# Boundary between the output phases and the next norm: the last tile's scaled copy, the scale/add order on the Vector engine, and the spreading of the root rows

A Trainium2 kernel in raw Bass, reviewed for correctness before it was run.

## The reference

~~~python
import jax, jax.numpy as jnp
from jax import lax
import numpy as np
import math
D_MODEL = 1024
BATCH = 1
SEQ = 512
DEPTH = 1
CTX_LEN = 256
GRID_W = 64
RET_W = D_MODEL // 2
RET_HEADS = 4
RET_HEAD_DIM = RET_W // RET_HEADS
FOURIER_W = D_MODEL - RET_W
FOURIER_GROUPS = 4
FOURIER_GROUP_DIM = FOURIER_W // FOURIER_GROUPS
MIX_W = RET_W + FOURIER_W
IN_W = 4 * RET_W + FOURIER_W
D_FF = ((8 * D_MODEL // 3 + 127) // 128) * 128
CONV_WIDTH = 3
CHUNK = 128
ROPE_BASE = 10000.0
NORM_EPS = 1e-6
N_MOD = 6
def rms_norm(x, g):
    xf = x.astype(jnp.float32)
    xf = xf * lax.rsqrt(jnp.mean(xf * xf, axis=-1, keepdims=True) + NORM_EPS)
    return xf.astype(x.dtype) * g
def modulate(h, shift, scale):
    return h * (1 + scale) + shift
def adaln(cond, w, b):
    return jnp.split(jax.nn.silu(cond) @ w + b, N_MOD, axis=-1)
def split_heads(t):
    bsz, length, _ = t.shape
    return t.reshape(bsz, length, RET_HEADS, RET_HEAD_DIM).transpose(0, 2, 1, 3).astype(jnp.float32)
def axial_rope(length):
    t = jnp.arange(length)
    row = (t // GRID_W).astype(jnp.float32)
    col = (t % GRID_W).astype(jnp.float32)
    n_freq = RET_HEAD_DIM // 4
    freqs = ROPE_BASE ** (-jnp.arange(n_freq, dtype=jnp.float32) / n_freq)
    ang = jnp.concatenate([row[:, None] * freqs, col[:, None] * freqs], axis=-1)
    return jnp.cos(ang), jnp.sin(ang)
def apply_rope(t, cos, sin):
    half = RET_HEAD_DIM // 2
    t1, t2 = t[..., :half], t[..., half:]
    return jnp.concatenate([t1 * cos - t2 * sin, t1 * sin + t2 * cos], axis=-1)
def retention_scan(q, k, v, log_gamma, init_state, strict):
    bsz, heads, length, dk = q.shape
    dv = v.shape[-1]
    n_chunks = length // CHUNK
    pos = jnp.arange(CHUNK, dtype=jnp.float32)
    diff = pos[:, None] - pos[None, :]
    mask = diff > 0 if strict else diff >= 0
    dmask = jnp.where(mask[None], jnp.exp(jnp.where(mask, diff, 0.0)[None] * log_gamma[:, None, None]), 0.0)
    qc = q.reshape(bsz, heads, n_chunks, CHUNK, dk)
    kc = k.reshape(bsz, heads, n_chunks, CHUNK, dk)
    vc = v.reshape(bsz, heads, n_chunks, CHUNK, dv)
    scores = jnp.einsum('bhncd,bhnmd->bhncm', qc, kc) * dmask[:, None]
    intra = jnp.einsum('bhncm,bhnme->bhnce', scores, vc)
    zeta = jnp.exp((CHUNK - 1 - pos)[None, :] * log_gamma[:, None])
    xi = jnp.exp((pos + 1)[None, :] * log_gamma[:, None])
    kv = jnp.einsum('bhnmd,bhnme->nbhde', kc * zeta[None, :, None, :, None], vc)
    chunk_decay = jnp.exp(CHUNK * log_gamma)[None, :, None, None]
    def step(state, kv_i):
        return state * chunk_decay + kv_i, state
    _, prev = lax.scan(step, init_state, kv)
    cross = jnp.einsum('bhncd,nbhde->bhnce', qc * xi[None, :, None, :, None], prev)
    return (intra + cross).reshape(bsz, heads, length, dv)
def context_states(h_ctx, w_in, lg_f, lg_b):
    kv = h_ctx @ w_in[:, RET_W:3 * RET_W]
    k, v = jnp.split(kv, 2, axis=-1)
    k = split_heads(k) * RET_HEAD_DIM ** -0.5
    v = split_heads(v)
    length = k.shape[2]
    m = jnp.arange(length, dtype=jnp.float32)
    w_f = jnp.exp((length - 1 - m)[None, :] * lg_f[:, None])
    w_b = jnp.exp(m[None, :] * lg_b[:, None])
    s_f = jnp.einsum('bhld,hl,bhle->bhde', k, w_f, v)
    s_b = jnp.einsum('bhld,hl,bhle->bhde', k, w_b, v)
    return s_f, s_b
def fourier_mix(f):
    bsz, length, _ = f.shape
    fg = f.reshape(bsz, length, FOURIER_GROUPS, FOURIER_GROUP_DIM).astype(jnp.float32)
    out = jnp.fft.fft2(fg, axes=(1, 3), norm="ortho").real
    return out.reshape(bsz, length, FOURIER_W).astype(f.dtype)
def token_mixer(h, w_in, w_out, lg_f, lg_b, init_f, init_b, rope):
    proj = h @ w_in
    q, k, v, g, f = jnp.split(proj, [RET_W, 2 * RET_W, 3 * RET_W, 4 * RET_W], axis=-1)
    q = split_heads(q)
    k = split_heads(k) * RET_HEAD_DIM ** -0.5
    v = split_heads(v)
    if rope is not None:
        q = apply_rope(q, *rope)
        k = apply_rope(k, *rope)
    o_f = retention_scan(q, k, v, lg_f, init_f, strict=False)
    flip = lambda t: jnp.flip(t, axis=2)
    o_b = flip(retention_scan(flip(q), flip(k), flip(v), lg_b, init_b, strict=True))
    o = o_f + o_b
    o = o * lax.rsqrt(jnp.mean(o * o, axis=-1, keepdims=True) + NORM_EPS)
    bsz, length = h.shape[0], h.shape[1]
    o = o.transpose(0, 2, 1, 3).reshape(bsz, length, RET_W).astype(h.dtype)
    ret = o * jax.nn.silu(g)
    return jnp.concatenate([ret, fourier_mix(f)], axis=-1) @ w_out
def conv_ffn(h, w_up, conv_w, conv_b, w_down, rows):
    bsz, length, _ = h.shape
    u = (h @ w_up).reshape(bsz, rows, length // rows, 2 * D_FF)
    up = jnp.pad(u, ((0, 0), (0, 0), (1, 1), (0, 0)))
    u = up[:, :, :-2] * conv_w[0] + up[:, :, 1:-1] * conv_w[1] + up[:, :, 2:] * conv_w[2] + conv_b
    a, b = jnp.split(u.reshape(bsz, length, 2 * D_FF), 2, axis=-1)
    return (jax.nn.silu(a) * b) @ w_down
def first_inputs(seed: int = 0) -> dict:
    key = jax.random.key(seed)
    ks = jax.random.split(key, 20)
    nrm = lambda k, shape, s: jax.random.normal(k, shape, jnp.float32) * s
    base = 1.0 - 2.0 ** (-5.0 - jnp.arange(RET_HEADS, dtype=jnp.float32))
    logit = jnp.log(base / (1.0 - base))
    return {
        "x": nrm(ks[0], (BATCH, SEQ, D_MODEL), 1.0),
        "c": nrm(ks[1], (BATCH, D_MODEL), 1.0),
        "ctx": nrm(ks[2], (BATCH, CTX_LEN, D_MODEL), 1.0),
        "c_ctx": nrm(ks[3], (D_MODEL,), 1.0),
        "w_ada": nrm(ks[4], (DEPTH, D_MODEL, N_MOD * D_MODEL), D_MODEL ** -0.5),
        "b_ada": nrm(ks[5], (DEPTH, N_MOD * D_MODEL), 0.02),
        "g_mix_pre": 1.0 + nrm(ks[6], (DEPTH, D_MODEL), 0.05),
        "g_mix_post": 1.0 + nrm(ks[7], (DEPTH, D_MODEL), 0.05),
        "g_ffn_pre": 1.0 + nrm(ks[8], (DEPTH, D_MODEL), 0.05),
        "g_ffn_post": 1.0 + nrm(ks[9], (DEPTH, D_MODEL), 0.05),
        "w_in": nrm(ks[10], (DEPTH, D_MODEL, IN_W), D_MODEL ** -0.5),
        "ret_decay_fwd": logit[None] + nrm(ks[11], (DEPTH, RET_HEADS), 0.1),
        "ret_decay_bwd": logit[None] + nrm(ks[12], (DEPTH, RET_HEADS), 0.1),
        "w_out": nrm(ks[13], (DEPTH, MIX_W, D_MODEL), MIX_W ** -0.5),
        "w_up": nrm(ks[14], (DEPTH, D_MODEL, 2 * D_FF), D_MODEL ** -0.5),
        "conv_w": nrm(ks[15], (DEPTH, CONV_WIDTH, 2 * D_FF), CONV_WIDTH ** -0.5),
        "conv_b": nrm(ks[16], (DEPTH, 2 * D_FF), 0.02),
        "w_down": nrm(ks[17], (DEPTH, D_FF, D_MODEL), D_FF ** -0.5),
    }
def first_block(x, c, ctx, c_ctx, w_ada, b_ada, g_mix_pre, g_mix_post, g_ffn_pre, g_ffn_post,
              w_in, ret_decay_fwd, ret_decay_bwd, w_out, w_up, conv_w, conv_b, w_down):
    seq_len = x.shape[1]
    rows = seq_len // GRID_W
    rope = axial_rope(seq_len)
    ctx_s = ctx
    for layer in range(DEPTH):
        lg_f = jax.nn.log_sigmoid(ret_decay_fwd[layer].astype(jnp.float32))
        lg_b = jax.nn.log_sigmoid(ret_decay_bwd[layer].astype(jnp.float32))
        sh_a, sc_a, gt_a, sh_f, sc_f, gt_f = [m[:, None, :] for m in adaln(c, w_ada[layer], b_ada[layer])]
        csh_a, csc_a, cgt_a, csh_f, csc_f, cgt_f = adaln(c_ctx, w_ada[layer], b_ada[layer])
        h_ctx = modulate(rms_norm(ctx_s, g_mix_pre[layer]), csh_a, csc_a)
        s_f, s_b = context_states(h_ctx, w_in[layer], lg_f, lg_b)
        h_lat = modulate(rms_norm(x, g_mix_pre[layer]), sh_a, sc_a)
        mix = token_mixer(h_lat, w_in[layer], w_out[layer], lg_f, lg_b, s_f, s_b, rope)
        x = x + gt_a * rms_norm(mix, g_mix_post[layer])
        h_ffn = modulate(rms_norm(x, g_ffn_pre[layer]), sh_f, sc_f)
        ffn = conv_ffn(h_ffn, w_up[layer], conv_w[layer], conv_b[layer], w_down[layer], rows)
        x = x + gt_f * rms_norm(ffn, g_ffn_post[layer])
        if layer + 1 < DEPTH:
            zero = jnp.zeros_like(s_f)
            mix_c = token_mixer(h_ctx, w_in[layer], w_out[layer], lg_f, lg_b, zero, zero, None)
            ctx_s = ctx_s + cgt_a * rms_norm(mix_c, g_mix_post[layer])
            h_cffn = modulate(rms_norm(ctx_s, g_ffn_pre[layer]), csh_f, csc_f)
            ffn_c = conv_ffn(h_cffn, w_up[layer], conv_w[layer], conv_b[layer], w_down[layer], 1)
            ctx_s = ctx_s + cgt_f * rms_norm(ffn_c, g_ffn_post[layer])
    return x
CONV_WIDTH_2 = D_MODEL // 2
CONV_KERNEL = 31
N_HEADS = 8
HEAD_DIM = 64
ATT_WIDTH = N_HEADS * HEAD_DIM
N_BRANCH = 2
D_FF_2 = -(-8 * D_MODEL // (3 * 256)) * 256
IN_COLS = 2 * CONV_WIDTH_2 + 3 * ATT_WIDTH + N_BRANCH * D_MODEL
Q_BLOCK = 128
EPS = 1e-6
def rmsnorm(x, g):
    xf = x.astype(jnp.float32)
    y = xf * lax.rsqrt(jnp.mean(xf * xf, axis=-1, keepdims=True) + EPS)
    return (y * g.astype(jnp.float32)).astype(x.dtype)
def layernorm(x, g, b):
    xf = x.astype(jnp.float32)
    mu = jnp.mean(xf, axis=-1, keepdims=True)
    xc = xf - mu
    y = xc * lax.rsqrt(jnp.mean(xc * xc, axis=-1, keepdims=True) + EPS)
    return (y * g.astype(jnp.float32) + b.astype(jnp.float32)).astype(x.dtype)
def causal_depthwise_conv(u, w, b):
    ch = u.shape[-1]
    y = lax.conv_general_dilated(
        u, w[:, None, :].astype(u.dtype), window_strides=(1,), padding=[(CONV_KERNEL - 1, 0)],
        dimension_numbers=("NWC", "WIO", "NWC"), feature_group_count=ch)
    return y + b
def stick_breaking_attention(q, k, v):
    s_len = q.shape[1]
    scale = 1.0 / math.sqrt(q.shape[-1])
    qf = q.astype(jnp.float32) * scale
    kf = k.astype(jnp.float32)
    vf = v.astype(jnp.float32)
    outs = []
    for start in range(0, s_len, Q_BLOCK):
        end = start + Q_BLOCK
        z = jnp.einsum("bqhd,bkhd->bhqk", qf[:, start:end], kf[:, :end])
        t_idx = start + jnp.arange(Q_BLOCK)[:, None]
        s_idx = jnp.arange(end)[None, :]
        causal = s_idx < t_idx
        log_keep = jnp.where(causal, jax.nn.log_sigmoid(-z), 0.0)
        log_after = lax.cumsum(log_keep, axis=3, reverse=True) - log_keep
        a = jnp.where(causal, jnp.exp(jax.nn.log_sigmoid(z) + log_after), 0.0)
        outs.append(jnp.einsum("bhqk,bkhd->bqhd", a, vf[:, :end]))
    return jnp.concatenate(outs, axis=1).astype(q.dtype)
def hybrid_mixer(h, w_in, conv_w, conv_b, conv_ln_g, conv_ln_b, w_conv_out, w_att_out, w_o):
    b, s, _ = h.shape
    proj = h @ w_in
    glu_in, qkv, gates = jnp.split(proj, [2 * CONV_WIDTH_2, 2 * CONV_WIDTH_2 + 3 * ATT_WIDTH], axis=-1)
    u_val, u_gate = jnp.split(glu_in, 2, axis=-1)
    u = u_val * jax.nn.sigmoid(u_gate)
    u = causal_depthwise_conv(u, conv_w, conv_b)
    u = jax.nn.silu(layernorm(u, conv_ln_g, conv_ln_b))
    y_conv = u @ w_conv_out
    qkv = qkv.reshape(b, s, 3, N_HEADS, HEAD_DIM)
    o = stick_breaking_attention(qkv[:, :, 0], qkv[:, :, 1], qkv[:, :, 2])
    y_att = o.reshape(b, s, ATT_WIDTH) @ w_att_out
    g_conv, g_att = jnp.split(gates, 2, axis=-1)
    merged = jax.nn.sigmoid(g_conv) * y_conv + jax.nn.sigmoid(g_att) * y_att
    return merged @ w_o
def swiglu_ffn(h, w_ffn_in, w_ffn_out):
    gate, up = jnp.split(h @ w_ffn_in, 2, axis=-1)
    return (jax.nn.silu(gate) * up) @ w_ffn_out
def _normal(k, shape, scale):
    return jax.random.normal(k, shape, jnp.float32) * scale
def second_inputs(seed: int = 0) -> dict:
    key = jax.random.key(seed)
    ks = jax.random.split(key, 20)
    D = D_MODEL
    return {
        "x": _normal(ks[0], (BATCH, SEQ, D), 1.0),
        "c": _normal(ks[1], (BATCH, D), 1.0),
        "ada_w": _normal(ks[2], (DEPTH, D, 6 * D), D ** -0.5),
        "ada_b": _normal(ks[3], (DEPTH, 6 * D), 0.02),
        "pre_mix_g": 1.0 + _normal(ks[4], (DEPTH, D), 0.02),
        "post_mix_g": 1.0 + _normal(ks[5], (DEPTH, D), 0.02),
        "pre_ffn_g": 1.0 + _normal(ks[6], (DEPTH, D), 0.02),
        "post_ffn_g": 1.0 + _normal(ks[7], (DEPTH, D), 0.02),
        "w_in": _normal(ks[8], (DEPTH, D, IN_COLS), D ** -0.5),
        "conv_w": _normal(ks[9], (DEPTH, CONV_KERNEL, CONV_WIDTH_2), CONV_KERNEL ** -0.5),
        "conv_b": _normal(ks[10], (DEPTH, CONV_WIDTH_2), 0.02),
        "conv_ln_g": 1.0 + _normal(ks[11], (DEPTH, CONV_WIDTH_2), 0.02),
        "conv_ln_b": _normal(ks[12], (DEPTH, CONV_WIDTH_2), 0.02),
        "w_conv_out": _normal(ks[13], (DEPTH, CONV_WIDTH_2, D), CONV_WIDTH_2 ** -0.5),
        "w_att_out": _normal(ks[14], (DEPTH, ATT_WIDTH, D), ATT_WIDTH ** -0.5),
        "w_o": _normal(ks[15], (DEPTH, D, D), D ** -0.5),
        "w_ffn_in": _normal(ks[16], (DEPTH, D, 2 * D_FF_2), D ** -0.5),
        "w_ffn_out": _normal(ks[17], (DEPTH, D_FF_2, D), D_FF_2 ** -0.5),
    }
def second_block(x, c, ada_w, ada_b, pre_mix_g, post_mix_g, pre_ffn_g, post_ffn_g, w_in, conv_w, conv_b,
              conv_ln_g, conv_ln_b, w_conv_out, w_att_out, w_o, w_ffn_in, w_ffn_out):
    c_act = jax.nn.silu(c)
    for l in range(DEPTH):
        mod = c_act @ ada_w[l] + ada_b[l]
        sh1, sc1, ga1, sh2, sc2, ga2 = [m[:, None, :] for m in jnp.split(mod, 6, axis=-1)]
        h = rmsnorm(x, pre_mix_g[l]) * (1.0 + sc1) + sh1
        y = hybrid_mixer(h, w_in[l], conv_w[l], conv_b[l], conv_ln_g[l], conv_ln_b[l],
                         w_conv_out[l], w_att_out[l], w_o[l])
        x = x + ga1 * rmsnorm(y, post_mix_g[l])
        h = rmsnorm(x, pre_ffn_g[l]) * (1.0 + sc2) + sh2
        y = swiglu_ffn(h, w_ffn_in[l], w_ffn_out[l])
        x = x + ga2 * rmsnorm(y, post_ffn_g[l])
    return x
def setup_inputs(seed=0):
    out = dict(first_inputs(seed))
    for name, value in second_inputs(seed + 1).items():
        if name != "x":
            out[name + "_2"] = value
    return out
def reference(
    x, c, ctx, c_ctx, w_ada, b_ada, g_mix_pre, g_mix_post, g_ffn_pre, g_ffn_post, w_in,
    ret_decay_fwd, ret_decay_bwd, w_out, w_up, conv_w, conv_b, w_down, c_2, ada_w_2, ada_b_2,
    pre_mix_g_2, post_mix_g_2, pre_ffn_g_2, post_ffn_g_2, w_in_2, conv_w_2, conv_b_2,
    conv_ln_g_2, conv_ln_b_2, w_conv_out_2, w_att_out_2, w_o_2, w_ffn_in_2, w_ffn_out_2,
):
    x = first_block(
        x, c, ctx, c_ctx, w_ada, b_ada, g_mix_pre, g_mix_post, g_ffn_pre, g_ffn_post, w_in,
        ret_decay_fwd, ret_decay_bwd, w_out, w_up, conv_w, conv_b, w_down,
    )
    return second_block(
        x, c_2, ada_w_2, ada_b_2, pre_mix_g_2, post_mix_g_2, pre_ffn_g_2, post_ffn_g_2, w_in_2,
        conv_w_2, conv_b_2, conv_ln_g_2, conv_ln_b_2, w_conv_out_2, w_att_out_2, w_o_2,
        w_ffn_in_2, w_ffn_out_2,
    )
_drawn_inputs = setup_inputs
def setup_inputs(seed=0):
    import zlib
    import numpy as np
    out = dict(_drawn_inputs(seed))
    spreads = {}
    factors = {'conv_b': 5.012,
     'pre_mix_g_2': 5.974,
     'post_mix_g_2': 6.766,
     'pre_ffn_g_2': 16.84,
     'post_ffn_g_2': 29.122,
     'conv_b_2': 8.0,
     'conv_ln_g_2': 29.369,
     'conv_ln_b_2': 28.141}
    for name, (base, spread) in spreads.items():
        noise = np.random.default_rng([zlib.crc32(name.encode()), seed]).standard_normal(out[name].shape)
        drawn = base * np.exp(spread * noise) if base else spread * noise
        out[name] = __import__('jax').numpy.asarray(drawn.astype(out[name].dtype))
    for name, factor in factors.items():
        out[name] = (out[name] * factor).astype(out[name].dtype)
    return out
~~~

## The kernel before

This version passed the check below.

Parts that the change does not touch are left out, as marked.

~~~python
from contextlib import ExitStack
import numpy as np
import concourse.bass as bass
from concourse import mybir
P = 128
D, L, LC = 1024, 512, 256
KT = D // P
TT, TC = L // P, LC // P
HEADS, HD = 4, 128
RET = HEADS * HD
GROUPS = 4
FF = ((8 * D // 3 + 127) // 128) * 128
FT = FF // P
ROW = 64
NH2, HD2 = 8, 64
CW = 512
CT = CW // P
TAPS = 31
EPS = 1e-6
CH = 2048
NEG = -1e30
C_Q, C_KV, C_F, C_DFT, C_G = 0, 2, 6, 9, (8, 10)
C_OUT = 11
C_UP = 15
C_DOWN = C_UP + FT
C_U = C_DOWN + 12
C_K2, C_V2, C_Q2, C_GATES = C_U + 4, C_U + 6, C_U + 8, C_U + 10
C_MERGE = C_GATES + 8
C_O = C_MERGE + 4
C_UP2 = C_O + 4
C_DOWN2 = C_UP2 + FT
N_CHUNKS = C_DOWN2 + FT // 2
ADA_FIRST = 8
ADA_W = 1024
ADA_GROUPS = 10
STEPS_UP = 24
STEPS_DOWN = STEPS_UP + FT + 12
STEPS = KT * ADA_GROUPS
VECS = [("c", KT), ("cc", KT), ("c2", KT), ("b_ada", 48), ("b_ada2", 48), ("g0", KT), ("p0", KT), ("g1", KT),
        ("p1", KT), ("g2", KT), ("p2", KT), ("g3", KT), ("p3", KT), ("cw", 3 * 2 * FT), ("cb", 2 * FT),
        ("cw2", TAPS * CT), ("cb2", CT), ("lng", CT), ("lnb", CT), ("dec", 2 * HEADS), ("mpos", 2 * TC)]
VAT = {}
# ... lines 43 to 46 left out
NV = _at
B_OUT, B_UP = 0, KT
B_DOWN = B_UP + 2 * FT
B_U = B_DOWN + KT
B_K2, B_V2, B_Q2, B_MERGE = B_U + 8, B_U + 12, B_U + 16, B_U + 20
B_O = B_MERGE + 16
B_UP2 = B_O + KT
B_DOWN2 = B_UP2 + 2 * FT
SHIFT_AT, SCALE_AT, GATE_AT = {1: 8, 2: 32, 3: 56}, {1: 16, 2: 40, 3: 64}, {0: 0, 1: 24, 2: 48, 3: 72}
PAIRS = 2 * NH2
SP_W = 11 * P
GATE_ORDER = (*range(12), "mean", 12, 13, "var", 14, 15)
HALVES = tuple(1 if j in (-1, 5, 10, 16) else 2 for j in range(-1, PAIRS + 1))
TAPS_AT = (2, 7, 4, 10, 5, 5, 7, 8, 5, 5, 7, 6)
GATE_HI_AT, GATE_LO_AT = (-1, 1, 4, 6, 8, 10, 12, 14), (0, 2, 5, 7, 9, 11, 13, 15)
SLOTS = 3
Y_BANKS = {0: (2, 3, 0, 1), 1: (2, 3, 0, 1), 2: (0, 1, 2, 3), 3: (2, 3, 0, 1)}
U_BANKS = (0, 2, 4, 2)
BAND = L + (TT - 1) * P
HALF, FOLD = L // 2, L // 2 + 2
DFT_W = 4 * FOLD
DOWN_AT = (0, 8, 14, FT)
MIX_ORDER = (4, 0, 5, 1, 6, 7, 2, 3)
def build(nc, weights, ada, ada_later, x_t, ctx_t, vecs, rope, band, pos, csd, masks, sel, x_rows, gain_row, out):
    F, R = mybir.dt.float32, mybir.dt.float32r
    ALU, ACT = mybir.AluOpType, mybir.ActivationFunctionType
    mult, add, sub = ALU.mult, ALU.add, ALU.subtract
    stack = ExitStack()
    with stack:
        KB = 1024
# ... lines 77 to 90 left out
        ACC_AT = base[0]
# ... lines 92 to 110 left out
        W_AT = base[0]
        raw, WH = fix("raw", [P, SLOTS, CH]), fix("WH", [P, SLOTS, CH], R)
        WL = over("WL", [P, SLOTS, CH], W_AT, R)
        HALF_AT = base[0]
        ada_half = fix("ada_half", [P, 2, ADA_W])
        U = base[0]
# ... lines 117 to 152 left out
        GH, GL = over("GH", [P, FT, L], U, R), over("GL", [P, FT, L], U + 44 * KB, R)
# ... lines 154 to 179 left out
        bank = [stack.enter_context(nc.psum_tensor(f"bank{i}", [P, 512], F)) for i in range(8)]
        sems = {}
        class Sems:
            def __getattr__(self, name):
                if name not in sems:
                    sems[name] = stack.enter_context(nc.semaphore(name))
                return sems[name]
        s = Sems()
        x_in = [stack.enter_context(nc.semaphore(f"x{i}_in")) for i in range(4)]
        adaf_in = [stack.enter_context(nc.semaphore(f"adaf{i}_in")) for i in range(ADA_FIRST)]
        raw_in = [stack.enter_context(nc.semaphore(f"raw{i}_in")) for i in range(SLOTS)]
        ada_in = [stack.enter_context(nc.semaphore(f"ada_half{i}_in")) for i in range(2)]
# ... lines 192 to 297 left out
        def _(act):
            A = nc.scalar.activation
            own = Chain(act, s.act_own)
            def split_hi(c, width=CH):
                slot = c % SLOTS
                act.wait_ge(raw_in[slot], 16 * (c // SLOTS) + 16)
                A(WH[:, slot, 0:width], raw[:, slot, 0:width], ACT.Copy).then_inc(s.hi_done, 1)
            def norm_hi(m, tmp, hi, width, mul_s, done_s, shift):
                for k in range(KT):
                    act.wait_ge(mul_s, m * KT + k + 1)
                    A(hi[:, k, :], tmp[:, k % 4, 0:width], ACT.Identity, bias=shift(k)).then_inc(done_s, 1)
            def inverse_root(to, mean_of, scale, ready):
                own.link(A(to, mean_of, ACT.Ln, bias=eps[:, :], scale=scale))
                A(to, to, ACT.Exp, scale=-0.5).then_inc(ready, 1)
            def pin_ln_exp():
                act.preload_act_table_set("natural_log_exp_and_others")
# ... lines 314 to 326 left out
            def half_hi(c, half):
                at = slice(CH // 2 * half, CH // 2 * half + CH // 2)
                if half == 0:
                    act.wait_ge(raw_in[c], 16)
                A(WH[:, c, at], raw[:, c, at], ACT.Copy).then_inc(s.hi_done if half else s.hi_half, 1)
            for c in range(KT):
                act.wait_ge(s.mod0_sum, c + 1)
                if c >= 2:
                    act.wait_ge(s.mod0_done, c - 1)
                A(m0row[:, c % 2, :], bank[6 + c % 2][:, 0:256], ACT.Copy).then_inc(s.mod0_row, 1)
                if c == 0:
                    half_hi(0, 0)
# ... lines 339 to 355 left out
            def rope_pair(p, bank0, dst, c, of, first):
                for n in range(2):
# ... lines 358 to 360 left out
                    A(swapped[0:64, n, :], bank[bank0 + n][64:128, :], ACT.Copy)
                    A(swapped[64:128, n, :], bank[bank0 + n][0:64, :], ACT.Copy).then_inc(s.rope_swap, 1)
                for n in range(2):
                    act.wait_ge(s.rope_sum, first + 2 * p + n + 1)
                    A(dst[:, 2 * p + n, :], summed[:, n, :], ACT.Copy).then_inc(s.rope_hi, 1)
            def states_hi(p):
                act.wait_ge(s.state_done, p + 1)
                A(sH[:, :, 2 * p:2 * p + 2, :],
                  bank[3][:, :].rearrange("p (d h e) -> p d h e", d=2, h=2), ACT.Copy).then_inc(s.state_hi, 1)
            def decays(h):
                act.wait_ge(s.decay_arg, h + 1)
# ... lines 372 to 379 left out
            for d in range(2):
                for h in range(HEADS):
                    A(zeta[:, d, h, :], v("mpos", d * TC, TC), ACT.Exp,
                      scale=lg[:, 0, d * HEADS + h:d * HEADS + h + 1]).then_inc(s.zeta_exp, 1)
            act.wait_ge(s.tables_in, 32)
            A(csdH[:, :], csd_in[:, :], ACT.Copy).then_inc(s.csd_hi, 1)
            for p in range(2):
                if p:
# ... lines 388 to 392 left out
                for tt in range(TC):
                    act.wait_ge(s.kc_scaled, 2 * p + tt + 1)
                    if p:
                        act.wait_ge(s.state_done, p)
                    A(kcH[:, tt, :, :], kctmp[:, :, :], ACT.Copy).then_inc(s.kc_hi, 1)
                if p:
                    decays(0)
                act.wait_ge(s.mm_done, done(C_KV + 2 * p + 1, 2, 3))
                A(vcH[:, :, :], bank[2][:, :].rearrange("p (t e) -> p t e", t=2), ACT.Copy).then_inc(s.vc_hi, 1)
            def token_decays(h):
                if h:
                    act.wait_ge(s.cross_read, h)
                else:
                    act.wait_ge(s.places_in, 32)
                A(xi[:, 0, :], posT[:, :], ACT.Exp, scale=lg[:, 0, h:h + 1]).then_inc(s.xi_ready, 1)
                A(xi[:, 1, :], posT[:, :], ACT.Exp, scale=lg[:, 1, HEADS + h:HEADS + h + 1],
                  bias=lg[:, 2, HEADS + h:HEADS + h + 1]).then_inc(s.xi_ready, 1)
# ... lines 410 to 431 left out
            def edge(i):
# ... lines 433 to 435 left out
                A(fold[:, i % 2, :, 0], bank[2 + i % 2][:, 0:L:HALF], ACT.Copy)
                A(upper[:, i % 2, 1:HALF], bank[2 + i % 2][:, L - 1:HALF:-1], ACT.Copy).then_inc(s.f_edge, 1)
            def fold_hi(i):
                act.wait_ge(s.f_sum, i + 1)
                A(fH[:, i, :], fold[:, i % 2, :, :], ACT.Copy).then_inc(s.f_hi, 1)
            def feature_hi(g):
                act.wait_ge(s.fc_done, g + 1)
                if g >= 2:
                    transformed(act, g - 2)
                A(fcH[:, g % 2, :], bank[4 + g % 2][:, :], ACT.Copy).then_inc(s.fc_hi, 1)
            def middle_of(g):
                transformed(act, g)
                A(middle[:, g:g + 1], bank[6 if g % 2 == 0 else 2][:, 300:301], ACT.Copy).then_inc(s.middle_read, 1)
            def mix_rounded(g):
                act.wait_ge(s.mix_sum, g + 1)
                A(mixH[:, 4 + g, :], mixF[:, g % 2, :], ACT.Copy).then_inc(s.mix_hi, 1)
            def gate(i):
                act.wait_ge(s.mm_done, done(C_G[i // 2], i % 2, 2))
# ... lines 454 to 456 left out
            def gate_hi(i):
                act.wait_ge(s.g_mul, i + 1)
                A(mixH[:, i, :], scratch[:, i % 2, :], ACT.Copy).then_inc(s.mix_hi, 1)
            split_hi(C_F + 1)
            edge(0)
# ... lines 462 to 482 left out
            mix_rounded(1)
            gate(1)
            gate_hi(1)
            for g in (2, 3):
                middle_of(g)
                mix_rounded(g)
            split_hi(C_OUT)
            for i in (2, 3):
                gate(i)
                gate_hi(i)
            def out_squares(m, n, done_at):
                b = bank[Y_BANKS[m][n % 4]]
                to = sums[m][:, 0:2, :] if n == 0 else (scratch, odd_sq[m])[n % 2]
                act.wait_ge(s.mm_done, done_at)
                if n >= 3:
                    act.wait_ge(s.sq_added, 6 * m + n - 2)
                if n == 0:
                    act.wait_ge(s.gp_ready, m + 1)
                A(to[:, 0, :], b[:, :], ACT.Square).then_inc(s.yy_ready, 1)
                if n < KT - 1:
                    A(to[:, 1, :], b[:, :], ACT.Square, scale=gp[:, n:n + 1]).then_inc(s.zz_ready, 1)
                else:
                    A(yT[:, n, :], b[:, :], ACT.Copy, scale=gp[:, n:n + 1]).then_inc(s.zz_ready, 1)
            def out_phase(m, c0):
                pin_ln_exp()
                split_hi(c0 + 1)
                for p in range(4):
                    if p < 3:
                        split_hi(c0 + p + 2)
                    out_squares(m, 2 * p, done(c0 + p, 0, 2))
                    if p == 3:
                        split_hi(c0 + 5)
                    out_squares(m, 2 * p + 1, done(c0 + p, 1, 2))
            def down_phase(m, c0):
                pin_ln_exp()
                for p in range(4):
                    for j in range(3):
                        q = 3 * p + j
                        if q < 11:
                            split_hi(c0 + q + 2)
                    out_squares(m, 2 * p, done(c0 + 3 * p + 2, 0, 2))
                    if p == 3:
                        split_hi(c0 + 13)
                    out_squares(m, 2 * p + 1, done(c0 + 3 * p + 2, 1, 2))
            def y_root(m):
                act.wait_ge(s.ystat_done, m + 1)
                inverse_root(yroot, bank[4][:, 0:P], 1.0 / D, s.root_ready)
            def next_norm(m, c0):
                y_root(m - 1)
                act.wait_ge(s.sxx_ready, m + 1)
                inverse_root(xroot, sxx[:, :], 1.0 / D, s.xroot_ready)
                for k in range(KT):
                    if k == 4:
                        split_hi(c0 + 2)
                    act.wait_ge(s.norm_mul, m * KT + k + 1)
                    A(hH[:, k, :], tmp1[:, k % 4, :], ACT.Identity, bias=mod[:, SHIFT_AT[m] + k:SHIFT_AT[m] + k + 1])\
                        .then_inc(s.h_hi, 1)
            out_phase(0, C_OUT)
            next_norm(1, C_UP)
            act.preload_act_table(ACT.Silu)
            for t in range(FT):
                j = t % 2
                if t >= 2:
                    act.wait_ge(s.ffn_lo, t - 1)
                for x, tmp in enumerate((tA, tB)):
                    act.wait_ge(s.mm_done, done(C_UP + t, x, 2))
                    A(tmp[:, j, :], bank[2 * (t % 3) + x][:, :], ACT.Identity, bias=v("cb", x * FT + t),
                      scale=v("cw", 2 * FT + x * FT + t)).then_inc(s.conv_mid, 1)
                if t:
                    split_hi(C_UP + t + 2)
                act.wait_ge(s.bank_free, B_UP + 2 * t + 1)
                A(tA[:, j, :], tA[:, j, :], ACT.Silu).then_inc(s.ffn_silu, 1)
                act.wait_ge(s.ffn_mul, t + 1)
                A(GH[:, t, :], tB[:, j, :], ACT.Copy).then_inc(s.ffn_hi, 1)
            down_phase(1, C_DOWN)
            next_norm(2, C_U)
            for i in range(4):
# ... lines 560 to 562 left out
                if i >= 2:
                    act.wait_ge(s.bank_free, B_U + 2 * (i - 1))
                else:
                    act.wait_ge(s.h_lo, 3 * KT)
                A(scratch[:, i % 2, :], bank[U_BANKS[i] + 1][:, :], ACT.Sigmoid).then_inc(s.u_sig, 1)
            act.wait_ge(s.mask_in, 16)
            A(maskR[:, :, :], mask_in[:, :, :], ACT.Copy).then_inc(s.mask_ready, 1)
            for c0, ready in ((C_K2, s.k2_hi), (C_V2, None), (C_Q2, s.q2_hi)):
                for i in range(4):
# ... lines 572 to 577 left out
                    if c0 == C_K2:
                        A(k2H[:, i, :], bank[i][:, :], ACT.Copy).then_inc(ready, 1)
                    else:
                        A(q2H[:, i, :], bank[i][:, :], ACT.Copy, scale=HD2 ** -0.5).then_inc(ready, 1)
            pin_ln_exp()
            def gate_copy(i):
                act.wait_ge(s.mm_done, gate_done(i))
                A(gate_buf(i), bank[6 + GATE_ORDER.index(i) % 2][:, :], ACT.Copy).then_inc(s.gate_out, 1)
            def softplus(p):
                w = P * (p % 4 + 1)
# ... lines 588 to 592 left out
                for e in range(2):
                    act.wait_ge(s.sp_step, 4 * p + e + 1)
                    A(sptmp[:, e, 0:w], sptmp[:, e, 0:w], ACT.Exp, scale=-1.0).then_inc(s.sp_step, 1)
                for e in range(2):
                    act.wait_ge(s.sp_step, 4 * p + e + 3)
                    A(sptmp[:, e, 0:w], sptmp[:, e, 0:w], ACT.Ln, bias=1.0).then_inc(s.sp_ln, 1)
            def softplus_hi(p):
                w, at = P * (p % 4 + 1), sp_at(p)
                for e in range(2):
                    act.wait_ge(s.sp_sum, 2 * p + e + 1)
                    if p % 4 and p > 4:
                        act.wait_ge(s.arg_done, 8 * (p // 4))
                    A(spH[:, e, at:at + w], spF[p % 2][:, e, 0:w], ACT.Copy).then_inc(s.sp_hi, 1)
            def passed_hi(p):
                w, at = P * (p % 4 + 1), sp_at(p)
                for e in range(2):
                    act.wait_ge(s.arg_done, 2 * p + e + 1)
                    act.wait_ge(s.cum_sum, passed(p) - 1 + e)
                    A(spH[:, e, at + P:at + w], spF[p % 2][:, e, P:w], ACT.Copy).then_inc(s.cum_hi, 1)
            def weigh(p):
                w = P * (p % 4 + 1)
# ... lines 614 to 646 left out
            for k in range(CT):
                A(cacc[:, k, :], cacc[:, k, :], ACT.Silu, scale=v("lng", k), bias=v("lnb", k)).then_inc(s.c_silu, 1)
            for k in range(CT):
                act.wait_ge(s.c_silu, k + 1)
                A(cH[:, k, :], cacc[:, k, :], ACT.Copy).then_inc(s.c_hi, 1)
            gate_copy(15)
            def gate_sigmoids(n):
# ... lines 654 to 658 left out
            for p in range(4):
# ... lines 660 to 663 left out
                for n in (2 * p, 2 * p + 1):
                    act.wait_ge(s.mix_sum, GROUPS + n + 1)
                    A(mgH[:, n, :], scratch[:, 0, :], ACT.Copy).then_inc(s.mix_hi, 1)
            out_phase(2, C_O)
            next_norm(3, C_UP2)
            act.preload_act_table(ACT.Silu)
            for t in range(FT):
# ... lines 671 to 674 left out
                if t >= 2:
                    act.wait_ge(s.bank_free, B_UP2 + 2 * t - 2)
                A(tA[:, j, :], bank[2 * (t % 3)][:, :], ACT.Silu).then_inc(s.ffn_silu, 1)
                act.wait_ge(s.bank_free, B_UP2 + 2 * t + 2)
                A(GH[:, t, :], tB[:, j, :], ACT.Copy).then_inc(s.ffn_hi, 1)
            pin_ln_exp()
            for q in range(FT // 2 - 2):
                split_hi(C_DOWN2 + q + 2)
            for i in range(2 * TT):
                t, half = divmod(i, 2)
                act.wait_ge(s.y_done, i + 1)
                A(scratch[:, half, :], bank[i][:, :], ACT.Square, accum_out=ysum[:, i:i + 1]).then_inc(s.yy_ready, 1)
                if half:
                    act.wait_ge(s.yy_ready, 3 * KT + i + 1)
                    act.wait_ge(s.y_scaled, 3 * KT + 3 * t + 1)
                    own.link(A(yscale[:, t:t + 1], ysum[:, i:i + 1], ACT.Ln, bias=ybias[:, t:t + 1], scale=1.0 / D))
                    A(yscale[:, t:t + 1], yscale[:, t:t + 1], ACT.Exp, scale=-0.5).then_inc(s.root_ready, 1)
        @block.vector
        def _(dve):
            V = nc.vector
            TT_, TS, STT = V.tensor_tensor, V.tensor_scalar, V.scalar_tensor_tensor
# ... lines 696 to 963 left out
            ada_steps(2)
            feature_lo(2)
            feature_lo(3)
            unfold(1)
            gate(1)
            ada_step()
            unfold(2)
            unfold(3)
            split_lo(C_OUT)
            gate(2)
            ada_steps(2)
            gate(3)
            ada_step()
            def post_gain(m):
                at = GATE_AT[m]
                TT_(gp[:, :], mod[:, at:at + KT], v(f"p{m}", 0, KT), mult).then_inc(s.gp_ready, 1)
                dve.wait_ge(s.gp_ready, m + 1)
                TT_(gp_last[:, :], gp[:, KT - 1:KT], gp[:, KT - 1:KT], mult).then_inc(s.gp_squared, 1)
            def out_tile(m, n, free0):
                if n == KT - 1:
                    b = bank[Y_BANKS[m][n % 4]]
                    dve.wait_ge(s.zz_ready, m * KT + n + 1)
                    dve.wait_ge(s.xy_added, 6 * m + 6)
                    STT(last_xy[m][:, :], b[:, :], gp[:, n:n + 1], xT[:, n, :], mult, mult).then_inc(s.bank_free, 1)
                    return
                dve.wait_ge(s.zz_ready, m * KT + n + 1)
                TS(yT[:, n, :], bank[Y_BANKS[m][n % 4]][:, :], gp[:, n:n + 1], None, mult).then_inc(s.bank_free, 1)
                xy = sums[m][:, 2, :] if n == 0 else last_xy[m][:, :]
                dve.wait_ge(s.bank_free, free0 + n + 1)
                TT_(xy, yT[:, n, :], xT[:, n, :], mult).then_inc(s.xy_ready, 1)
                if n >= 1:
                    sq = (scratch, odd_sq[m])[n % 2]
                    if n > 1:
                        dve.wait_ge(s.sq_added, 6 * m + n - 1)
                    TT_(sums[m][:, 0:2, :], sums[m][:, 0:2, :], sq[:, :, :], add).then_inc(s.sq_added, 1)
                    dve.wait_ge(s.xy_ready, m * (KT - 1) + n + 1)
                    if n > 1:
                        dve.wait_ge(s.xy_added, 6 * m + n - 1)
                    TT_(sums[m][:, 2, :], sums[m][:, 2, :], xy, add).then_inc(s.xy_added, 1)
            def boundary(m, c0):
                r, r2, t = bank[4][:, :], bank[5][:, :], xsum
                def scale_y(k):
                    TT_(yT[:, k, :], yT[:, k, :], r, mult).then_inc(s.y_scaled, 1)
                def add_x(k):
                    dve.wait_ge(s.y_scaled, KT * m + k + 1)
                    TT_(xT[:, k, :], xT[:, k, :], yT[:, k, :], add).then_inc(s.x_new, 1)
                at = SCALE_AT[m + 1]
                STT(gm[:, 0, :], mod[:, at:at + KT], 1.0, v(f"g{m + 1}", 0, KT), add, mult).then_inc(s.gm_ready, 1)
                dve.wait_ge(s.root_ready, m + 1)
                dve.wait_ge(s.zstat_done, m + 1)
                own.link(TT_(t, bank[5][:, 0:P], yroot, mult))
                dve.wait_ge(s.xystat_done, m + 1)
                own.link(STT(t, bank[6][:, 0:P], 2.0, t, mult, add))
                own.link(TT_(t, t, yroot, mult))
                own.link(TT_(sxx[:, :], sxx[:, :], t, add))
                TS(sxx[:, :], sxx[:, :], 0.0, None, ALU.max).then_inc(s.sxx_ready, 1)
                dve.wait_ge(s.y_spread, m + 1)
                scale_y(0)
                scale_y(1)
                add_x(0)
                dve.wait_ge(s.gm_ready, m + 1)
                dve.wait_ge(s.x_spread, m + 2)
                at = SHIFT_AT[m + 1]
                for k in range(KT):
                    dve.wait_ge(s.x_new, KT * m + k + 1)
                    if k >= 4:
                        dve.wait_ge(s.h_lo, KT * (m + 1) + k - 3)
                    STT(tmp1[:, k % 4, :], xT[:, k, :], gm[:, 0, k:k + 1], r2, mult, mult).then_inc(s.norm_mul, 1)
                    if k < KT - 2:
                        scale_y(k + 2)
                    if k < KT - 1:
                        add_x(k + 1)
                    dve.wait_ge(s.h_hi, KT * (m + 1) + k + 1)
                    STT(hL[:, k, :], tmp1[:, k % 4, :], mod[:, at + k:at + k + 1], hH[:, k, :], add, sub)\
                        .then_inc(s.h_lo, 1)
                split_lo_parts(c0 + 2, m)
            def out_phase(m, c0, free0, after, steps=(0, 0, 0, 0)):
                post_gain(m)
                split_lo(c0 + 1)
                for p in range(4):
                    if p < 3:
                        split_lo(c0 + p + 2)
                        ada_steps(steps[p])
                    out_tile(m, 2 * p, free0)
                    if p == 3:
                        split_lo(c0 + 5)
                        if m == 0:
                            modulation(2, 8, 24)
                    out_tile(m, 2 * p + 1, free0)
                boundary(m, after)
            def down_phase(m, c0, free0, after):
                post_gain(m)
                for p in range(4):
# ... lines 1057 to 1070 left out
            for t in range(FT):
# ... lines 1072 to 1079 left out
                for x, (to, b, w) in enumerate(views):
                    STT(to[:, :, 0:ROW - 1], b[:, :, 1:ROW], v("cw", w + 4 * FT), to[:, :, 0:ROW - 1], mult, add)\
                        .then_inc(s.bank_free, 1)
                if t:
                    split_lo(C_UP + t + 2)
                dve.wait_ge(s.bank_free, B_UP + 2 * t + 2)
                dve.wait_ge(s.ffn_silu, t + 1)
                TT_(tB[:, j, :], tA[:, j, :], tB[:, j, :], mult).then_inc(s.ffn_mul, 1)
# ... lines 1088 to 1095 left out
            for i in range(4):
                if i in (1, 2):
                    split_lo(C_U + i + 2)
                dve.wait_ge(s.u_sig, i + 1)
                TT_(uT[:, i, :], bank[U_BANKS[i]][:, :], scratch[:, i % 2, :], mult).then_inc(s.bank_free, 2)
            conv_n = [0]
            def conv_taps(count):
                for _ in range(count):
# ... lines 1104 to 1109 left out
                    if shift == 0:
                        dve.wait_ge(s.bank_free, B_K2)
                        TS(cacc[:, k, :], uT[:, k, :], w, v("cb2", k), mult, add).then_inc(s.conv_tap, 1)
                    else:
# ... lines 1114 to 1116 left out
            for c0, ready in ((C_K2, s.k2_hi), (C_V2, s.mm_done), (C_Q2, s.q2_hi)):
                for i in range(4):
# ... lines 1119 to 1131 left out
                    else:
                        ins = STT(q2L[:, i, :], bank[i][:, :], HD2 ** -0.5, q2H[:, i, :], mult, sub)
                    ins.then_inc(s.bank_free, 1)
            modulation(5, 48, 80)
            def softplus_sum(p):
# ... lines 1137 to 1158 left out
            def head_pair(a):
# ... lines 1160 to 1162 left out
                TT_(q2L[:, a, :], bank[4 + a % 2][:, :], q2H[:, a, :], sub).then_inc(s.o2_lo, 1)
            def channel_sum(src):
                n = 3 if src is lnsq else 0
                for k in range(1, CT):
# ... lines 1167 to 1208 left out
            for p in range(4):
                if p < 3:
                    split_lo(C_MERGE + p + 2)
                for x in range(2):
# ... lines 1213 to 1217 left out
                    TT_(scratch[:, 0, :], gate_buf(n), bank[2 * x][:, :], mult)
                    TT_(scratch[:, 1, :], gate_buf(8 + n), bank[2 * x + 1][:, :], mult).then_inc(s.bank_free, 2)
                    dve.wait_ge(s.bank_free, B_MERGE + 2 * (n + 1))
                    TT_(scratch[:, 0, :], scratch[:, 0, :], scratch[:, 1, :], add).then_inc(s.mix_sum, 1)
                    dve.wait_ge(s.mix_hi, KT + n + 1)
# ... lines 1223 to 1228 left out
            for t in range(FT):
# ... lines 1230 to 1237 left out
                dve.wait_ge(s.mm_done, done(C_UP2 + t, 1, 2))
                TT_(tB[:, j, :], tA[:, j, :], bank[2 * (t % 3) + 1][:, :], mult).then_inc(s.bank_free, 2)
                dve.wait_ge(s.ffn_hi, FT + t + 1)
                TT_(GL[:, t, :], tB[:, j, :], GH[:, t, :], sub).then_inc(s.ffn_lo, 1)
# ... lines 1242 to 1244 left out
            for i in range(2 * TT):
                t, half = divmod(i, 2)
                at = slice(CW * half, CW * half + CW)
                dve.wait_ge(s.yy_ready, 3 * KT + i + 1)
                if half == 0:
                    TS(ybias[:, t:t + 1], ysum[:, i:i + 1], 1.0 / D, EPS, mult, add).then_inc(s.y_scaled, 1)
# ... lines 1251 to 1259 left out
        def _(pe):
# ... lines 1261 to 1281 left out
                        wh, wl = wblock(c, kb, P * n, P * n + P)
                        ins = mm3(bank[to[n]][:, :], wh, wl, src_h[:, k, :], src_l[:, k, :], x == 0, x == len(ks) - 1)
                        if x == len(ks) - 1:
                            ins.then_inc(s.mm_done, step(n, of))
            ALL = [(k, k) for k in range(KT)]
            def mod_sum(first, groups):
                pe.wait_ge(s.ada_read, KT * (first + groups))
                for q in range(4):
                    at = 32 * first + q
                    ins = mm(bank[7][32 * q:32 * q + 32, KT * first:KT * (first + groups)], selT[:, :],
                             quarter[:, at:at + 32 * groups - 3:4], start=True, stop=True, skip_group_check=True)
                ins.then_inc(s.mod_summed, 1)
            pe.wait_ge(s.const_set, 3)
            pe.wait_ge(s.pair_ready, 2)
            def token_sums(b, src, start, stop, by=ones[:, 0:32]):
                for q in range(4):
                    ins = mm(bank[b][32 * q:32 * q + 32, 0:P], by, src[:, P * q:P * q + P], start=start,
                             stop=stop, skip_group_check=True)
                return ins
            def spread(b, src):
                for q in range(4):
                    ins = mm(bank[b][:, P * q:P * q + P], lift[:, q:q + 1].to_broadcast([P, P]), src[:, :], start=True,
                             stop=True, skip_group_check=True)
                return ins
            def turn(c):
                pe.wait_ge(s.mod0_row, c + 1)
                for j in range(2):
                    ins = mm(bank[6 + c % 2][:, 256 + 2 * j:258 + 2 * j], m0row[:, c % 2, P * j:P * j + P], selT[:, 0:2],
                             start=True, stop=True, skip_group_check=True)
                ins.then_inc(s.mod0_done, 1)
            def rows_in(c, k):
                for n in range(2):
                    wh, wl = wblock(c, k, P * n, P * n + P)
                    ins = mm3(bank[2 * c + n][:, :], wh, wl, hH[:, k, :], hL[:, k, :], k == 0, k == KT - 1)
                    if k == KT - 1:
                        ins.then_inc(s.mm_done, step(n, 2))
            def run_in(times):
                for _ in range(times):
                    mm(bank[3][:, 0:NV], ones[:, :], vec[:, :], start=True, stop=True)
            pe.wait_ge(s.vec_in, 16)
            run_in(2)
            for k in range(KT):
                pe.wait_ge(s.sq_own if k % 2 else s.sq_ready, k // 2 + 1)
# ... lines 1325 to 1361 left out
            for p in range(2):
                slot, c = 0, C_KV + 2 * p
                have(c)
                for n in range(2):
# ... lines 1366 to 1368 left out
                    if p == 0 and n == 0:
                        pe.wait_ge(s.sq_used, KT - 1)
                        pe.wait_ge(s.sxx_ready, 1)
                        mm(bank[4][:, 0:LC], ones[:, :], csqacc[:, :], start=True, stop=True).then_inc(s.stat_done, 1)
                def states(q):
                    pe.wait_ge(s.kc_lo, 2 * q + 2)
# ... lines 1375 to 1413 left out
            def o_stat(h):
                pe.wait_ge(s.osq_ready, h + 1)
                if h:
                    pe.wait_ge(s.oroot_ready, h)
                mm(bank[1][:, :], ones[:, :], scratch[:, 1, :], start=True, stop=True).then_inc(s.ostat_done, 1)
            pe.wait_ge(s.kc_lo, 4)
            for i in range(TT * HEADS + 2):
# ... lines 1421 to 1528 left out
                    mm(bank[7][:, :], wblock(c, 0, 0, P)[0], still, start=True, stop=True)
            def late_stats(m):
                early_stats(m)
                pe.wait_ge(s.yy_ready, (m + 1) * KT)
                token_sums(4, odd_sq[m][:, 0, :], False, True).then_inc(s.ystat_done, 1)
                pe.wait_ge(s.gp_squared, m + 1)
                token_sums(5, odd_sq[m][:, 0, :], False, True, gp_last[:, 0:1].to_broadcast([P, 32]))\
                    .then_inc(s.zstat_done, 1)
                pe.wait_ge(s.hi_done, (C_UP, C_U, C_UP2)[m] + 1)
                pe.wait_ge(s.mod_read, (2, 5, 6)[m])
                keep_running(m, 2)
                pe.wait_ge(s.bank_free, (B_UP, B_U, B_UP2)[m])
                token_sums(6, last_xy[m][:, :], False, True).then_inc(s.xystat_done, 1)
                pe.wait_ge(s.const_set, 9)
                pe.wait_ge(s.root_ready, m + 1)
                spread(4, yroot).then_inc(s.y_spread, 1)
                keep_running(m, 4)
                pe.wait_ge(s.xroot_ready, m + 2)
                spread(5, xroot).then_inc(s.x_spread, 1)
                keep_running(m, 5)
            def lead(c, banks, at):
                have(c + 1)
                for k in range(KT):
                    pe.wait_ge(s.h_hi, at + k + 1)
                    for j in range(2):
                        for x in range(2):
                            wh, wl = wblock(c + j, k, P * x, P * x + P)
                            o = bank[banks[j] + x][:, :]
                            mm(o, wh, hH[:, k, :], start=(k == 0), stop=False)
                            mm(o, wl, hH[:, k, :], start=False, stop=False)
                    pe.wait_ge(s.h_lo, at + k + 1)
                    for j in range(2):
                        for x in range(2):
                            wh, wl = wblock(c + j, k, P * x, P * x + P)
                            ins = mm(bank[banks[j] + x][:, :], wh, hL[:, k, :], start=False, stop=(k == KT - 1))
                            if k == KT - 1:
                                ins.then_inc(s.mm_done, step(x, 2))
            def third(c, bank0, m):
                for k in range(KT):
                    if k == 6:
                        have(c)
                    elif k % 2 == 0:
                        pe.wait_ge(s.lo_part, 3 * m + k // 2 + 1)
# ... lines 1572 to 1576 left out
            def free(t):
                pe.wait_ge(s.bank_free, t - 3)
            def out_phase(m, c0, free0, src_h, src_l, ready, order=ALL):
                for p in range(4):
# ... lines 1581 to 1617 left out
            out_phase(0, C_OUT, B_OUT, mixH, mixL, (s.mix_lo, 0), [(k, k) for k in MIX_ORDER])
            pe.wait_ge(s.bank_free, B_UP)
            lead(C_UP, (0, 2), KT)
            third(C_UP + 2, 4, 0)
            for t in range(3, FT):
                have(C_UP + t)
                for x in range(2):
                    pe.wait_ge(s.bank_free, B_UP + 2 * (t - 3) + x + 1)
                    project(bank[2 * (t % 3) + x][:, :], C_UP + t, x, hH, hL, ALL).then_inc(s.mm_done, step(x, 2))
            mod_sum(3, 2)
            down_phase(1, C_DOWN, B_DOWN, 0)
            pe.wait_ge(s.bank_free, B_U)
            lead(C_U, U_BANKS, 2 * KT)
            third(C_U + 2, U_BANKS[2], 1)
            have(C_U + 3)
            pe.wait_ge(s.bank_free, B_U + 4)
            for x in range(2):
                project(bank[U_BANKS[3] + x][:, :], C_U + 3, x, hH, hL, ALL).then_inc(s.mm_done, step(x, 2))
# ... lines 1636 to 1689 left out
            def scores(p):
                a, x = divmod(p, 4)
                j, w = 3 - x, P * (x + 1)
                if p == 0:
                    pe.wait_ge(s.bank_free, B_Q2 + 2)
                elif p == 1:
                    pe.wait_ge(s.bank_free, B_MERGE)
                else:
                    pe.wait_ge(s.at_exp, 2 * p - 2)
# ... lines 1699 to 1774 left out
            Q = FT // 2
# ... lines 1776 to 1848 left out
def kernel(x, c, ctx, c_ctx, w_ada, b_ada, g_mix_pre, g_mix_post, g_ffn_pre, g_ffn_post, w_in,
# ... lines 1850 to 1871 left out
    arrays = {"weights": stream, "ada": ada, "ada_later": ada_later, "x_t": feature_major(x, L), "ctx_t": feature_major(ctx, LC),
              "vecs": vecs, "rope": rope, "band": band, "pos": pos, "csd": csd, "masks": masks,
              "sel": np.tile(np.eye(32, dtype=np.float32), (4, 1))}
    arrays = {k: np.ascontiguousarray(a) for k, a in arrays.items()}
    nc = bacc.Bacc("TRN2", target_bir_lowering=False, num_devices=1, dynamic_dma_scratch_size=1024)
    args = {k: nc.dram_tensor(k, a.shape, mybir.dt.float32, kind="ExternalInput").ap() for k, a in arrays.items()}
    out = nc.dram_tensor("out_t", (L, D), mybir.dt.float32, kind="ExternalOutput").ap()
    x_rows = nc.dram_tensor("x_rows", (L, D), mybir.dt.float32, kind="Internal").ap()
    gain_row = nc.dram_tensor("gain_row", (D,), mybir.dt.float32, kind="Internal").ap()
# ... lines 1881 to 1884 left out
~~~

## The change

The change shortens the serial stretch between an output projection and the next normalised projection. The scaled copy of the last output tile leaves the path to the cross-term statistic: ScalarE makes it after the y root, and VectorE starts its product as soon as the square has been read. The boundary loop then scales each tile just before adding it, so the first norm product starts earlier. The spread of the root rows contracts only the 32 partitions that hold each token block, so its four matmuls use separate row groups.

~~~diff
--- before.py
+++ after.py
@@ -500,10 +500,8 @@
                     act.wait_ge(s.gp_ready, m + 1)
                 A(to[:, 0, :], b[:, :], ACT.Square).then_inc(s.yy_ready, 1)
                 if n < KT - 1:
                     A(to[:, 1, :], b[:, :], ACT.Square, scale=gp[:, n:n + 1]).then_inc(s.zz_ready, 1)
-                else:
-                    A(yT[:, n, :], b[:, :], ACT.Copy, scale=gp[:, n:n + 1]).then_inc(s.zz_ready, 1)
             def out_phase(m, c0):
                 pin_ln_exp()
                 split_hi(c0 + 1)
                 for p in range(4):
@@ -528,8 +526,10 @@
                 act.wait_ge(s.ystat_done, m + 1)
                 inverse_root(yroot, bank[4][:, 0:P], 1.0 / D, s.root_ready)
             def next_norm(m, c0):
                 y_root(m - 1)
+                act.wait_ge(s.bank_free, (B_UP, B_U, B_UP2)[m - 1])
+                A(yT[:, KT - 1, :], bank[Y_BANKS[m - 1][3]][:, :], ACT.Copy, scale=gp[:, KT - 1:KT]).then_inc(s.zz_ready, 1)
                 act.wait_ge(s.sxx_ready, m + 1)
                 inverse_root(xroot, sxx[:, :], 1.0 / D, s.xroot_ready)
                 for k in range(KT):
                     if k == 4:
@@ -981,9 +981,9 @@
                 TT_(gp_last[:, :], gp[:, KT - 1:KT], gp[:, KT - 1:KT], mult).then_inc(s.gp_squared, 1)
             def out_tile(m, n, free0):
                 if n == KT - 1:
                     b = bank[Y_BANKS[m][n % 4]]
-                    dve.wait_ge(s.zz_ready, m * KT + n + 1)
+                    dve.wait_ge(s.yy_ready, m * KT + n + 1)
                     dve.wait_ge(s.xy_added, 6 * m + 6)
                     STT(last_xy[m][:, :], b[:, :], gp[:, n:n + 1], xT[:, n, :], mult, mult).then_inc(s.bank_free, 1)
                     return
                 dve.wait_ge(s.zz_ready, m * KT + n + 1)
@@ -1002,8 +1002,10 @@
                     TT_(sums[m][:, 2, :], sums[m][:, 2, :], xy, add).then_inc(s.xy_added, 1)
             def boundary(m, c0):
                 r, r2, t = bank[4][:, :], bank[5][:, :], xsum
                 def scale_y(k):
+                    if k == KT - 1:
+                        dve.wait_ge(s.zz_ready, (m + 1) * KT)
                     TT_(yT[:, k, :], yT[:, k, :], r, mult).then_inc(s.y_scaled, 1)
                 def add_x(k):
                     dve.wait_ge(s.y_scaled, KT * m + k + 1)
                     TT_(xT[:, k, :], xT[:, k, :], yT[:, k, :], add).then_inc(s.x_new, 1)
@@ -1018,9 +1020,8 @@
                 own.link(TT_(sxx[:, :], sxx[:, :], t, add))
                 TS(sxx[:, :], sxx[:, :], 0.0, None, ALU.max).then_inc(s.sxx_ready, 1)
                 dve.wait_ge(s.y_spread, m + 1)
                 scale_y(0)
-                scale_y(1)
                 add_x(0)
                 dve.wait_ge(s.gm_ready, m + 1)
                 dve.wait_ge(s.x_spread, m + 2)
                 at = SHIFT_AT[m + 1]
@@ -1028,11 +1029,10 @@
                     dve.wait_ge(s.x_new, KT * m + k + 1)
                     if k >= 4:
                         dve.wait_ge(s.h_lo, KT * (m + 1) + k - 3)
                     STT(tmp1[:, k % 4, :], xT[:, k, :], gm[:, 0, k:k + 1], r2, mult, mult).then_inc(s.norm_mul, 1)
-                    if k < KT - 2:
-                        scale_y(k + 2)
                     if k < KT - 1:
+                        scale_y(k + 1)
                         add_x(k + 1)
                     dve.wait_ge(s.h_hi, KT * (m + 1) + k + 1)
                     STT(hL[:, k, :], tmp1[:, k % 4, :], mod[:, at + k:at + k + 1], hH[:, k, :], add, sub)\
                         .then_inc(s.h_lo, 1)
@@ -1299,9 +1299,10 @@
                              stop=stop, skip_group_check=True)
                 return ins
             def spread(b, src):
                 for q in range(4):
-                    ins = mm(bank[b][:, P * q:P * q + P], lift[:, q:q + 1].to_broadcast([P, P]), src[:, :], start=True,
+                    r = slice(32 * q, 32 * q + 32)
+                    ins = mm(bank[b][:, P * q:P * q + P], lift[r, q:q + 1].to_broadcast([32, P]), src[r, :], start=True,
                              stop=True, skip_group_check=True)
                 return ins
             def turn(c):
                 pe.wait_ge(s.mod0_row, c + 1)
@@ -1546,8 +1547,9 @@
                 pe.wait_ge(s.xroot_ready, m + 2)
                 spread(5, xroot).then_inc(s.x_spread, 1)
                 keep_running(m, 5)
             def lead(c, banks, at):
+                pe.wait_ge(s.zz_ready, at)
                 have(c + 1)
                 for k in range(KT):
                     pe.wait_ge(s.h_hi, at + k + 1)
                     for j in range(2):
~~~

## The check

The check is the build for the chip, then a run in the instruction-level simulator with its race detector on. The run must end, and the outputs must be finite and agree with the reference within bounds. The ways it can end:

A. it passes
B. a data race: two accesses to the same memory (SBUF, PSUM or DRAM) that nothing orders, a PSUM bank conflict among them
C. a semaphore race: a wait that different increments can meet, or an increment or clear that is not ordered with a wait and can change what the wait sees
D. deadlock or hang: instructions wait on each other for ever, whether the build finds the cycle, the simulator stops, or the run times out
E. NaN or inf turns up in an output or on the way
F. wrong values: finite, but they differ from the reference by more than the check allows
G. a read of memory that was never written or still holds another tile's data, or an access out of bounds
H. the build refuses the kernel: no space, an operand or instruction that the hardware rules do not allow, or a check of the builder such as low-precision accumulation
I. the chip stops the program with an error

## The review, before the run

**Last tile's PSUM bank.** The bank is `bank[Y_BANKS[m][3]]`, which is 1, 1, 3 for m = 0, 1, 2.
- ScalarE squares it and raises `yy_ready`. VectorE now waits `yy_ready, m * KT + n + 1`, reads the bank in the STT and raises `bank_free`.
- ScalarE waits `bank_free, (B_UP, B_U, B_UP2)[m - 1]` before the moved Copy. Phase 0 raises `bank_free` seven times in the TS branch and once in the STT, so 8 = `B_UP` is exactly the STT. `B_U = B_DOWN + KT` and `B_UP2 = B_O + KT` agree.
- The two readers therefore never share the bank.
- `bank_free` no longer covers the Copy, but the next writer, `lead`, now has `pe.wait_ge(s.zz_ready, at)`. The visible calls pass 8 and 16; the third lies in omitted lines and should pass 24. PE has also passed `xroot_ready, m + 2` in `late_stats`, which ScalarE raises after the Copy, so the order holds twice.

**zz_ready count.** There are seven increments in `out_squares` and one in `next_norm`, so eight per phase, all from ScalarE in order. `scale_y(7)` waits `(m + 1) * KT`, which is exactly the Copy. The other visible waits, n ≤ 6, are unchanged.

**yT[:, 7].** ScalarE writes it after `bank_free`, which VectorE raises long after the previous boundary's `add_x(7)`. VectorE reads it after `zz_ready`. Its live range only shrinks, so no overlay gains a conflict.

**gp.** ScalarE now reads `gp[:, 7]` later. The next `post_gain` follows `scale_y(7)` on VectorE, and that waited for the Copy. Safe.

**Deadlock.** ScalarE waits `ystat_done`, raises `root_ready`, waits `bank_free`, copies, then waits `sxx_ready`. VectorE's STT needs only `yy_ready` and its own `xy_added`. PE's statistics need `yy_ready`, `bank_free` and `root_ready`, none of which comes after the Copy. By `lead`, the Copy is done. No cycle.

**Scale/add order.** `scale_y(0)` and `add_x(0)` come first, then k = 0..6 runs `scale_y(k + 1)` and `add_x(k + 1)`. That is eight `y_scaled` and eight `x_new` per boundary, with each `add_x` still waiting `KT * m + k + 1`. The phase-3 base `3 * KT` is unchanged. `scale_y(7)` reads bank 4 one iteration later (k = 6). PE reuses banks 4 and 5 only in `third`, after `lead` has waited for all eight `h_lo`, the seventh of which follows `scale_y(7)`.

**spread values.** `token_sums` fills partitions 32q..32q+31 with the same sums for token block q. For the old full contraction to be right, `lift[:, q]` must be zero outside those partitions, so slicing both operands by `r` drops only zero products. Both operands start at partition 32q, a legal row position. Each matmul has `start=True` on its own 128 columns, and nothing accumulates. The whole bank is rewritten.

**Least trusted place: spread.** The four matmuls now occupy row groups 0, 32, 64 and 96, and all write the same bank on all four quadrants, with no wait between them. The Trainium skill's "PSUM — Partial Sum Buffer" says writes from different row tiles into one bank × quadrant at once raise a collision on silicon, with an error measured from 4 columns up. Here there are 128 columns. No line of code closes this. `token_sums` is no precedent, because its column tiles land in different quadrants. Whether the check sees it depends on the simulator comparing two writes of one engine. The columns are disjoint, and the skill's "TensorE: Matmul & The Clock Gate" has matmuls start and finish in program order, so a detector that orders PE with itself reports nothing. On hardware, the slices should go to separate banks or keep the full contraction.

**Dtypes and numerics.** The operands and activation function are the old ones. Copy is in every table set.

A 0.66, B 0.18, C 0.02, D 0.03, E 0.01, F 0.03, G 0.01, H 0.04, I 0.02.

Forecast: A

## The result

The version failed with a data race.

~~~text
PsumBankConflict: PSUM bank conflict (core 0): PE WRITE(bank5) and the earlier PE WRITE(bank5) both use PSUM bank 5, partitions 0-31, and nothing orders them: the earlier instruction is PE instruction #36 and engine PE is only synchronized with PE instructions through #34. PSUM collision: two Tensor Engine matmuls from different row tiles (stationary operands at SBUF partitions 0 and 32, tiling mode 32x128) write the same PSUM bank quadrant (partitions 0-127 and 0-127) without ordering. The PE array runs different row tiles of one tiling mode concurrently; on trn2 this is NRT error 1004 (PSUM_COLLISION) at 4 or more fp32 columns per matmul and silently wrong sums at 1-2 columns. Order the two with a semaphore wait, or put them on different banks. (neuron-cc's scheduler fences such pairs, in a pass concourse does not run; Tile serializes the accesses to each PSUM bank.)
Prior Instruction I-4783 :  PE Matmult wait:S[xroot_ready]>=1 out=[dt.float32@bank5_set:[[512, 128], [1, 128]]] in=[dt.float32@rstd_53_set+128:[[512, 32], [1, 128]], dt.float32@lift_57_set:[[4, 32], [0, 128]]] start_tensor_calc=True stop_tensor_calc=True tile_size=(32, 128) tile_position=(0, 0) 
Current Instruction I-4784 :  PE Matmult out=[dt.float32@bank5_set+128:[[512, 128], [1, 128]]] in=[dt.float32@rstd_53_set+16512:[[512, 32], [1, 128]], dt.float32@lift_57_set+129:[[4, 32], [0, 128]]] start_tensor_calc=True stop_tensor_calc=True tile_size=(32, 128) tile_position=(32, 0) 
~~~

## The repair

A later version passed the same check. Against the failing version:

~~~diff
--- before.py
+++ after.py
@@ -1294,20 +1294,19 @@
             pe.wait_ge(s.const_set, 3)
             pe.wait_ge(s.pair_ready, 2)
             def token_sums(b, src, start, stop, by=ones[:, 0:32]):
                 for q in range(4):
                     ins = mm(bank[b][32 * q:32 * q + 32, 0:P], by, src[:, P * q:P * q + P], start=start,
                              stop=stop, skip_group_check=True)
                 return ins
             def spread(b, src):
                 for q in range(4):
-                    r = slice(32 * q, 32 * q + 32)
-                    ins = mm(bank[b][:, P * q:P * q + P], lift[r, q:q + 1].to_broadcast([32, P]), src[r, :], start=True,
+                    ins = mm(bank[b][:, P * q:P * q + P], lift[:, q:q + 1].to_broadcast([P, P]), src[:, :], start=True,
                              stop=True, skip_group_check=True)
                 return ins
             def turn(c):
                 pe.wait_ge(s.mod0_row, c + 1)
                 for j in range(2):
                     ins = mm(bank[6 + c % 2][:, 256 + 2 * j:258 + 2 * j], m0row[:, c % 2, P * j:P * j + P], selT[:, 0:2],
                              start=True, stop=True, skip_group_check=True)
                 ins.then_inc(s.mod0_done, 1)
             def rows_in(c, k):
~~~

## Why

The fault is in `spread`. The changed lines are `r = slice(32 * q, 32 * q + 32)` and the matmul on `lift[r, q:q + 1].to_broadcast([32, P])` and `src[r, :]`. Each trip of `for q in range(4)` now contracts 32 partitions that start at 32q. The four matmuls therefore sit on row tiles 0, 32, 64 and 96 of the array.

All four still write `bank[b][:, P * q:P * q + P]`, which is 128 columns of one bank on all 128 partitions. No wait stands between trips. They are four different row tiles writing the same four quadrants of one bank.

The tool's operands fit q = 0 and q = 1. The prior matmul reads `rstd_53_set+128` over 32 partitions and writes `bank5_set` at column 0, with `tile_position=(0, 0)`. The current one reads `rstd_53_set+16512`. With a row of 512 elements, that is 128 + 32 × 512, or partition 32 of the same columns. Its `lift` offset, 129, is 32 × 4 + 1: row 32, column 1. It writes at `bank5_set+128` with `tile_position=(32, 0)`. The columns are disjoint, but the bank and quadrants are the same, and the message names that as the collision: "two Tensor Engine matmuls from different row tiles".

The checker does not take issue order on PE as ordering here. It says PE is only synchronized through #34, while the earlier matmul is #36. The array runs different row tiles at the same time, so the second can write while the first is still writing.

The prior matmul carries `wait:S[xroot_ready]>=1`. The call in `late_stats` waits `pe.wait_ge(s.xroot_ready, m + 2)`, at least 2. The reported pair therefore belongs to an earlier spread into bank 5, in a part left out and ahead of the three boundaries.

Before the change, the operands were `lift[:, q:q + 1].to_broadcast([P, P])` and `src[:, :]`. Each matmul then used all 128 rows, so there was only one row tile, and successive matmuls could not run beside each other as different row tiles. `token_sums` is a different case: its outputs are `bank[b][32 * q:32 * q + 32, 0:P]`, so its four matmuls land in different quadrants.

The repair deletes the slice and restores those full-height operands, and touches nothing else. This is a cure: it removes the concurrent row tiles themselves. It gives up the packing of the four matmuls. The two remedies the tool names, separate banks or a semaphore wait between the matmuls, are not run.

The other hunks have no part in it. The moved Copy in `next_norm`, the `yy_ready` wait in `out_tile`, the `scale_y` order and the wait in `lead` all remain in the later version, which passes.

The report shows one pair only. That the remaining trips and the `spread(4, yroot)` calls would collide as well follows from the same lines, but is not run. Which instructions #34 and #35 are is not shown, nor is whether the values would have come out right.

## On a chip

Yes, a run on a chip would very likely fail too: the Trainium skill's page "PSUM — Partial Sum Buffer" records that two TensorE writes from different row tiles of one tiling mode into one bank × quadrant raise error 1004 at 4 or more fp32 columns, and here each writes 128. The tool message says the same. This kernel itself was not run on a chip.

## The review in hindsight

The review found the fault and forecast the other way. It named `spread` as the least trusted place, gave the rule on row tiles, counted 128 columns and wrote "No line of code closes this." Yet it gave A 0.66 and B 0.18.

The step that went wrong is "The columns are disjoint, and the skill's "TensorE: Matmul & The Clock Gate" has matmuls start and finish in program order, so a detector that orders PE with itself reports nothing." Both facts in it are right, but the conclusion does not follow from them. Disjoint columns do not help, because the rule the review had just stated is per bank × quadrant. Starting and finishing in order does not prevent two matmuls from overlapping in between, and overlapping row tiles are exactly what that rule is about.

That the detector orders PE with itself was a guess about the checker, set against a hardware rule. The check names PSUM bank conflicts under data races. The code was enough: operand starts 0, 32, 64 and 96, one output bank on all partitions, and no wait in the loop.

On the other hunks the later run agrees with the review: those it cleared on `zz_ready`, `bank_free` and the scale/add order stayed in the version that passed.

## What to carry to other kernels

When a matmul is narrowed to fewer contraction rows, list the start partition of its stationary operand next to its output bank and quadrants. Matmuls from different row tiles of one tiling mode may run at the same time, so check whether two of them write the same bank and quadrant with no semaphore wait or explicit drain between them; disjoint columns and program order on PE are not enough. `token_sums` is a different case: it keeps the full contraction height and splits by output partitions, so its writes land in different quadrants.
